# A change to a kernel

A Trainium2 kernel in raw Bass. Each change is traced through the code before it is run; then its result is given, and at the end why.

## The inputs

From the reference program:

~~~python
D_MODEL = 1024
BATCH = 1
SEQ = 256
DEPTH = 2
HEAD_DIM = 64
RET_HEADS = 4
FOX_HEADS = 4
RWKV_HEADS = 4
RET_W = RET_HEADS * HEAD_DIM
FOX_W = FOX_HEADS * HEAD_DIM
RWKV_W = RWKV_HEADS * HEAD_DIM
RET_CHUNK = 128
FOX_BLOCK = 128
ROPE_BASE = 10000.0
DECAY_LORA = 64
AAA_LORA = 64
GATE_LORA = 128
N_BRANCH = 3
D_FF = -(-(8 * D_MODEL) // (3 * 256)) * 256
NORM_EPS = 1e-6
RET_GN_EPS = 1e-5
RWKV_GN_EPS = 64e-5
RET_COLS = 4 * RET_W
FOX_COLS = 3 * FOX_W + FOX_HEADS
RWKV_COLS = 3 * RWKV_W + DECAY_LORA + AAA_LORA + GATE_LORA
GATE_COLS = N_BRANCH * D_MODEL
IN_COLS = RET_COLS + FOX_COLS + RWKV_COLS + GATE_COLS
GRID_W = 64
NQ_A = 4
NKV_A = 2
NQ_B = 4
NKV_B = 2
NH_C = 4
NQ_D = 4
NKV_D = 2
DIFF_DIM = HEAD_DIM // 2
BRANCH_W = 4 * HEAD_DIM
D_MIX = 4 * BRANCH_W
D_IN = (2 * NQ_A + 2 * NKV_A) * HEAD_DIM + (2 * NQ_B + 2 * NKV_B) * HEAD_DIM + 4 * NH_C * HEAD_DIM + (2 * NQ_D + 2 * NKV_D) * 2 * DIFF_DIM
Q_BLOCK = 128
WINDOW = 128
NA_KH = 8
NA_KW = 16
EPS = 1e-6
def setup_inputs(seed=0):
    out = dict(first_inputs(seed))
    for name, value in second_inputs(seed + 1).items():
        if name != "x":
            out[name + "_2"] = value
    return out
def setup_inputs(seed=0):
    import zlib
    import numpy as np
    out = dict(_drawn_inputs(seed))
    spreads = {}
    factors = {'ret_gn': 5.982,
     'fox_q_norm': 8.0,
     'fox_k_norm': 8.0,
     'rwkv_k_k': 8.0,
     'rwkv_k_a': 5.208,
     'rwkv_gn': 5.814,
     'norm_g_2': 6.055,
     'qn_a_2': 8.0,
     'kn_a_2': 8.0,
     'sink_b_2': 8.0,
     'rpb_c_2': 8.0,
     'lam_k1_2': 2.983,
     'lam_q2_2': 6.989,
     'lam_k2_2': 8.0,
     'subln_d_2': 8.0,
     'final_g_2': 2.783}
    for name, (base, spread) in spreads.items():
        noise = np.random.default_rng([zlib.crc32(name.encode()), seed]).standard_normal(out[name].shape)
        drawn = base * np.exp(spread * noise) if base else spread * noise
        out[name] = __import__('jax').numpy.asarray(drawn.astype(out[name].dtype))
    for name, factor in factors.items():
        out[name] = (out[name] * factor).astype(out[name].dtype)
    return out
~~~

## The kernel

This version passes the check below. Parts that the changes do not touch are left out, as marked.

~~~python
from contextlib import ExitStack
import numpy as np
import concourse.bass as bass
from concourse import mybir
F32 = mybir.dt.float32
F32R = mybir.dt.float32r
ALU = mybir.AluOpType
ACT = mybir.ActivationFunctionType
AX = mybir.AxisListType
P = 128
D = 1024
KT = D // P
S = 256
NT = S // P
DEPTH = 2
HD = 64
# ... lines 17 to 24 left out
RING = 6
# ... lines 26 to 104 left out
BRANCHES = [1, 0, 2]
# ... lines 106 to 109 left out
IN_STARTS = [RWKV0 + 256 * g for g in range(4)] + [256 * g for g in range(7)] + [GATE0 + 256 * m for m in GATE_ORDER]
TABLES = {n: v.shape[1] for n, v in constant_tables().items()}
# ... lines 112 to 118 stand in the diff
N_EARLY = sum(list(TABLES.values())[:N_EARLY])
def seen(t, causal):
    return (slice(0, P), slice(P, P + S))[t] if causal else slice(t * S, t * S + S)
def put(ap, at, n):
    dims = [list(d) for d in ap.ap]
    dims.insert(at, [0, n])
    return bass.AP(tensor=ap.tensor, offset=ap.offset, ap=dims)
class Signal:
    def __init__(self, ctx, nc, name, per, step=1, credit=0):
        self.sem = ctx.enter_context(nc.semaphore(name)) if isinstance(name, str) else name
        self.per, self.step, self.credit = per, step, credit
    def after(self, layer, k):
        return self.sem, layer * (self.per * self.step) + (k + self.credit) * self.step
# ... lines 132 to 134 left out
def build(nc, x_in, w_in, w_fox, lora_w, p_all, w_out, w_gate_up, w_down, cols, vec1, mu, w_in2, w_out2,
          vec2, rpb, tables, out):
    with ExitStack() as ctx:
        def sb(name, shape):
            return ctx.enter_context(nc.sbuf_tensor(name, shape, F32))
        def sig(name, per, step=1, credit=0):
            return Signal(ctx, nc, name, per, step, credit)
        bank = [ctx.enter_context(nc.psum_tensor(f"bank{b}", [P, 512], F32)) for b in range(8)]
# ... lines 143 to 148 left out
        ring = sb("ring", [P, RING, 2048])
# ... lines 150 to 156 left out
        table = sb("table", [P, N_TABLES])
        scratch_at = -(-nc.sbuf_base // 32) * 32
        scratch = sb("scratch", [P, 14336])
# ... lines 160 to 171 left out
        gate = arena[:, 0:6144].rearrange("p (m s) -> p m s", m=24)
# ... lines 173 to 183 left out
        root = sb("root", [P, S])
# ... lines 185 to 197 left out
        high2 = [(*in_high, in_third), (in_high[0], in_third, in_high[1])]
# ... lines 199 to 204 left out
        x_low = nc.alloc_sbuf_tensor_at("x_low", [P, KT, S], F32R, offset=x_at)
# ... lines 206 to 214 left out
        st = small[:, 16:512]
# ... lines 216 to 218 left out
        x_in_s = sig("x_first_half_in", 0, 16)
# ... lines 220 to 228 left out
        ring_in2 = [Signal(ctx, nc, ring_in[s].sem, U2[s], 16, credit=DEPTH * U1[s]) for s in range(RING)]
# ... lines 230 to 236 left out
        norms = Norm()
        in_hi = sig("in_high_done", 23)
        in_hi2 = goes_on(in_hi, G2)
# ... lines 240 to 244 left out
        first_in = sig("first_tables_in", 0, 16)
# ... lines 246 to 251 left out
        g_out = sig("g_out", 23)
# ... lines 253 to 346 left out
        gt_n = sig("gates_scaled", 6)
# ... lines 348 to 357 left out
        b_full = goes_on(g_full, G2)
        b_out = goes_on(g_out, G2)
# ... lines 360 to 370 left out
        b_mix = goes_on(rt_pc, 4)
# ... lines 372 to 377 left out
        rpb_in = sig("rpb_in", 1, 16)
# ... lines 379 to 385 stand in the diff
        r_t1, r_rot, r_t2 = (a.rearrange("p (t c) -> p t c", t=NT) for a in carve(10752, 1024, 1024, 1024))
# ... lines 387 to 390 left out
        fx, f_sp, f_c = (st[:, 400 + 8 * i:408 + 8 * i].rearrange("p (t h) -> p t h", t=NT) for i in range(3))
# ... lines 392 to 398 left out
        a_y = carve(13824, 512)[0]
        gT = a_y.rearrange("p (k s) -> p k s", k=2)
# ... lines 401 to 442 left out
        b_eg_t = carve(9728, 512)[0]
        b_t2 = carve(10240, 512)[0]
# ... lines 445 to 465 left out
        def _(sp):
            sp.dma_start(fresh[:, 0:4], x_in[:, 0:4]).then_inc(x_in_s.sem, 16)
            def load(signals, free, s, view, source):
                for f in free:
                    sp.wait_ge(*f)
                sp.dma_start(view, source).then_inc(signals[s].sem, 16)
# ... lines 472 to 475 left out
            for l in range(DEPTH):
                ll = slice(l, l + 1)
                for n in range(len(IN_STARTS)):
                    free = [g_full.after(l, n - 3)] if n >= 4 else [ffn_before(l, n)] if l else []
                    if l == 0 and n == 0:
# ... lines 481 to 484 left out
                        sp.dma_start(fresh[:, 4:8], x_in[:, 4:8]).then_inc(x_in_b.sem, 16)
# ... lines 486 to 492 left out
                    if n == 1:
                        sp.dma_start(w_f[:].rearrange("p k n -> p (k n)"), tile(w_fox[ll])).then_inc(wf_in.sem, 16)
                    if n == 4:
                        sp.dma_start(vec[:, 0:N_VEC1], vec1[ll].broadcast_to([P, N_VEC1])).then_inc(vec_in.sem, 16)
# ... lines 497 to 499 left out
                        sp.dma_start(w_mu, mu[ll].broadcast_to([P, 1024])).then_inc(mu_in.sem, 16)
# ... lines 501 to 503 left out
                for q, free in ((0, g_full.after(l, 22)), (1, g_full.after(l, 23)), (3, g_full.after(l, 23)), (2, mg.after(l, 4))):
                    s = SLOT1[26 + q]
                    load(ring_in, [free], s, ring[:, s, :], tile(w_out[ll, q]))
                def ffn_loads(it, half, free):
                    b = 3 * half
                    load(ring_in, [free[0]], b, ring[:, b, :], block_tile(w_gate_up, ll, it, 0))
                    load(ring_in, [free[1]], b + 1, ring[:, b + 1, :], block_tile(w_gate_up, ll, it, 1))
                    load(ring_in, [free[2]], b + 2, ring[:, b + 2, :], block_tile(w_down, ll, it, 0))
                def two_before(it):
                    return [w_lo[part].after(l, it - 1) for part in range(3)]
                ffn_loads(0, 0, [mg.after(l, 8), mg.after(l, 12), wo.after(l, KT)])
                ffn_loads(1, 1, [wo.after(l, KT), wo_half.after(l, 1), wo_half.after(l, 1)])
                with sp.Fori(0, FF_IT // 2 - 1) as j:
# ... lines 517 to 519 left out
            for l in range(DEPTH):
                ll = slice(l, l + 1)
                for n in range(G2):
                    if n < 4:
                        free = [ffn_before(DEPTH, n) if l == 0 else b_full.after(l - 1, G2) if n == 0 else wo2.after(l - 1, 1 + SLOT2[G2:].index(n))]
                    else:
                        free = [b_full.after(l, n - 3)]
                    load(ring_in2, free, SLOT2[n], ring[:, SLOT2[n], :], tile(w_in2[ll, n]))
                    if n == 4:
                        sp.wait_ge(*norms.summed.after(2 * DEPTH + l, 1))
                        sp.dma_start(vec[:, 0:N_VEC2], vec2[ll].broadcast_to([P, N_VEC2])).then_inc(vec2_in.sem, 16)
                    if n == 7:
                        sp.dma_start(bias_raw.rearrange("p t h r c -> p (t h r c)"), tile(rpb[ll])).then_inc(rpb_in.sem, 16)
# ... lines 533 to 542 stand in the diff
            def sum_squares(e):
                pe.wait_ge(*norms.folded.after(e, 1))
# ... lines 545 to 554 left out
            def spread_last():
                pe.wait_ge(*norms.root.after(FINAL, 1))
# ... lines 557 to 560 left out
            def split_operands(n, l=None):
                return (in_high[n % 2] if l is None else high2[l][n % 3]), in_low[n % 4]
            def token_major(w, out, t):
                for k in range(KT):
                    h = [v[:, k, t * P:(t + 1) * P] for v in (h_high, x_low)]
                    for i, (a, b) in enumerate(passes(h, [v[:, k, :] for v in w])):
                        last = mm(out, a, b, start=k == 0 and i == 0, stop=k == KT - 1 and i == 2)
                return last
            def half_pair(n, t, e, l=None, blocks=range(4)):
                w = [v[:].rearrange("p k n -> p (k n)").rearrange("p (k n) -> p k n", k=4) for v in split_operands(n, l)]
                for k in blocks:
                    c = n % 2 * 4 + k
                    if e is not None and n < 2 and t == 0 and k % 2 == 0:
                        pe.wait_ge(*norms.low.after(e, c // 2 + 1))
                    h = [v[:, c, t * P:(t + 1) * P] for v in (h_high, x_low)]
                    for i, (a, b) in enumerate(passes(h, [v[:, k, :] for v in w])):
# ... lines 577 to 583 left out
            def begin(n):
                w_high, w_low = (v[:].rearrange("p k n -> p (k n)").rearrange("p (k n) -> p k n", k=4) for v in split_operands(n))
                def part(h, w, k):
                    for t in range(NT):
                        last = mm(bank[t][:], h[:, 4 * n + k, t * P:(t + 1) * P], w[:, k, :],
                                  start=n == 0 and k == 0 and w is w_high and h is h_high, stop=n == 1 and k == 3 and w is w_low)
                    return last
                for half in range(2):
                    pe.wait_ge(*norms.high.after(0, 2 * n + half + 1))
# ... lines 593 to 599 stand in the diff
                for half in range(2):
                    pe.wait_ge(*(first_lo.after(0, n + 1) if half == 0 else in_lo.after(0, n + 1)))
                    for k in (2 * half, 2 * half + 1):
                        last = part(h_high, w_low, k)
                last.then_inc(g_full.sem, 1)
            def group(l, g):
                pe.wait_ge(*in_lo.after(l, g + 1))
                if g >= 4 and g % 2 == 0:
                    pe.wait_ge(*g_out.after(l, g - 2))
# ... lines 609 to 614 left out
            def fill(l, first, end):
                for n in range(first, end):
                    g, half, k2 = 11 + n // 4, n // 2 % 2, n % 2
                    if n % 4 == 0:
                        pe.wait_ge(*in_lo.after(l, g + 1))
                        pe.wait_ge(*g_out.after(l, 10 if g == 12 else g - 3))
                    for k in range(4 * k2, 4 * k2 + 4):
                        w = [v[:, k, half * P:(half + 1) * P] for v in split_operands(g)]
                        for i, (a, b) in enumerate(passes(w, (h_high[:, k, :], x_low[:, k, :]))):
# ... lines 624 to 935 left out
            def merge(l, i, blocks=range(4)):
# ... lines 937 to 941 left out
                for f2 in blocks:
                    n = 4 * i + f2
                    if n < 4:
                        pe.wait_ge(*g_out.after(l, 20 + n))
# ... lines 946 to 971 left out
            def ffn(l):
                e = 2 * l + 1
                def gate_up(it, half, first=False):
                    for part in range(2):
                        pe.wait_ge(*w_lo[part].after(l, it + 1))
                        w = [w_split[part][:, e, :].rearrange("p (k n) -> p k n", k=KT) for e in range(2)]
                        for f in range(2):
                            for k in range(KT):
                                if first and part == 0 and f == 0 and k % 2 == 0:
                                    pe.wait_ge(*norms.low.after(e, k // 2 + 1))
# ... lines 982 to 1018 left out
            for l in range(DEPTH):
                if l == 0:
                    begin(0)
                    begin(1)
                    pe.wait_ge(first_in.sem, 16)
# ... lines 1024 to 1104 left out
            def piece(l, n, blocks=range(KT)):
                if n >= 2 * G2:
# ... lines 1107 to 1115 left out
                    def part(m, k, a, b, stop=False):
                        return mm(bank[m // 2][:, m % 2 * S:(m % 2 + 1) * S], w[a][:, k, m * P:(m + 1) * P], m_[b][:, k, :],
                                  start=False, stop=stop)
# ... lines 1119 to 1149 left out
                if t == 1 and blocks.stop >= 4:
                    last.then_inc(b_full.sem, 1)
            def turn(l, base, jobs, ready, nready):
                pe.wait_ge(*ready.after(l, nready))
                for n, pieces in enumerate(jobs):
                    for i, piece in enumerate(pieces):
                        last = tp(bank[4 + n][:, i * P:(i + 1) * P], piece, ident)
                    last.then_inc(b_tp.sem, 1)
            def rows(n, w=HD):
                return slice(n % (P // w) * w, n % (P // w) * w + w)
# ... lines 1160 to 1163 left out
            for l in range(DEPTH):
                for n in range(10):
                    piece(l, n)
# ... lines 1167 to 1170 left out
                piece(l, 10)
                def attend(n, items, v, free, after):
                    scores, weigh, values = attention(l, att, 4 * n, 4 * n, items, 1, v, free)
# ... lines 1174 to 1181 stand in the diff
                    scores(2, 3)
                    weigh(1)
                    piece(l, p + 2)
                    values(0)
                    if n == 1:
                        piece(l, p + 3, range(2))
                    weigh(2)
                    piece(l, p + 3, range(2, 4) if n == 1 else range(KT))
# ... lines 1190 to 1192 left out
                    piece(l, p + 4)
# ... lines 1194 to 1201 left out
                piece(l, 26)
                scores(2, 3)
                weigh(0)
                piece(l, 27)
# ... lines 1206 to 1232 left out
            for t in range(NT):
                last = mm(bank[6][:, 4 * t:4 * t + 4], root[:, t * P:(t + 1) * P], tab["ones"][:, 0:4], start=True, stop=True)
# ... lines 1235 to 1237 left out
        def _(act):
            f = nc.scalar.activation
            def norm(e, source, save=None):
                for j in range(4):
# ... lines 1242 to 1244 left out
                    for k in (2 * j, 2 * j + 1):
                        last = f(h_high[:, k, :], source[:, k, :], ACT.Copy, scale=gain[:, e, k:k + 1])
# ... lines 1247 to 1250 left out
            def sums(e):
                act.wait_ge(*norms.summed.after(e, 1))
                f(sumsq, bank[4][:, 0:8].rearrange("p (t c) -> p t c", t=NT)[:, :, 0], ACT.Copy).then_inc(norms.sums.sem, 1)
            def scaled(to, source, scale):
                for t in range(NT):
                    last = f(to[:, t], source[:, t], ACT.Copy, scale=scale[:, t:t + 1])
                return last
# ... lines 1258 to 1263 stand in the diff
            def fetch_x(l, saved, back):
                act.wait_ge(*saved.after(l, 1))
                act.dma_start(x[:], x_kept).then_inc(back.sem, 16)
            def out_high(l, q, half=None):
                s = SLOT1[26 + q]
                act.wait_ge(*ring_in[s].after(l, SLOT1[:26 + q].count(s) + 1))
                c = slice(0, 2) if half is None else slice(half, half + 1)
                f(wo_high[q][:, c, :], ring[:, s, :].rearrange("p (k n) -> p k n", k=2)[:, c, :], ACT.Copy).then_inc(wo_hi.sem, 1)
            def merged_high(l, f2):
                act.wait_ge(*mg_out.after(l, 9 + f2))
                f(mT_high[:, 2 * f2:2 * f2 + 2, :], mT[:, 2 * f2:2 * f2 + 2, :], ACT.Copy).then_inc(mt_hi.sem, 1)
            def group(l, g, split=True):
# ... lines 1276 to 1280 left out
                if g == 1:
                    act.wait_ge(*norms.root.after(2 * l, 1))
                b = bank[g % 4][:].rearrange("p (t c) -> p t c", t=2)
                if g < PAIRED1:
                    if g % 2:
                        to = rw[:, :, (g - 1) * 256:(g + 1) * 256] if g < 4 else rf[:, :, (g - 5) * 256:(g - 3) * 256]
                        for t in range(NT):
                            last = f(to[:, t], bank[(g - 1 + t) % 4][:], ACT.Copy, scale=rstd_x[:, t:t + 1])
# ... lines 1289 to 1291 left out
                        last.then_inc(g_out.sem, 2)
                elif g < 11:
                    scaled(rf[:, :, (g - 4) * 256:(g - 3) * 256], b, rstd_x).then_inc(g_out.sem, 1)
                else:
                    m = 2 * GATE_ORDER[g - 11]
                    f(gate[:, m:m + 2, :], b, ACT.Copy).then_inc(g_out.sem, 1)
# ... lines 1298 to 1301 left out
            def gate_tanh(l, i):
                act.wait_ge(*gt_n.after(l, 2 * i + 2))
                g_ = gate[:, 16 - 8 * i:24 - 8 * i, :]
                f(g_, g_, ACT.Tanh, scale=0.5).then_inc(gt.sem, 1)
            def y_copy(l, b, tp_s, to, from_bank, done, scale=1.0):
                act.wait_ge(*tp_s.after(l, b + 1))
                f(to, from_bank[:].rearrange("p (c s) -> p c s", c=2), ACT.Copy, scale=scale).then_inc(done.sem, 1)
            def attention(l, a, i0, b0, comps, source, causal=False, sink=False):
                def exps(n):
# ... lines 1311 to 1321 left out
                    if sink:
                        last = f(st[:, 204 + 2 * n:206 + 2 * n], nmax[:, (i0 + n) * 2:(i0 + n) * 2 + 2], ACT.Exp, bias=v2("sink")[:, n:n + 1])
                    last.then_inc(a.ex.sem, 1)
                def copy(h):
                    act.wait_ge(*a.tp.after(l, b0 + h + 1))
                    w = seen(1, causal).stop
# ... lines 1328 to 1334 stand in the diff
            def first_high(j):
                act.wait_ge((x_in_s, x_in_b)[j // 2].sem, 16)
                for k in (2 * j, 2 * j + 1):
                    last = f(h_high[:, k, :], fresh[:, k, :], ACT.Copy, scale=gain[:, 0, k:k + 1])
# ... lines 1339 to 1341 left out
            first = ring[:, 0, :].rearrange("p (k n) -> p k n", k=KT)
            act.wait_ge(*ring_in[0].after(0, 1))
            f(in_high[0][:, 4:8, :], first[:, 4:8, :], ACT.Copy).then_inc(in_hi.sem, 1)
            first_high(2)
            first_high(3)
            second = ring[:, 1, :].rearrange("p (k n) -> p k n", k=KT)
            act.wait_ge(second_half_in.sem, 16)
            f(in_high[1][:, 0:4, :], second[:, 0:4, :], ACT.Copy).then_inc(second_hi.sem, 1)
            act.wait_ge(*ring_in[1].after(0, 1))
            f(in_high[1][:, 4:8, :], second[:, 4:8, :], ACT.Copy).then_inc(in_hi.sem, 1)
# ... lines 1352 to 1354 left out
            for l in range(DEPTH):
# ... lines 1356 to 1358 left out
                f(f_parts, bank[6][:, 0:S], ACT.Copy).then_inc(f_parted.sem, 1)
# ... lines 1360 to 1378 left out
                f(w_g, bank[4][:], ACT.Copy).then_inc(rl_g.sem, 1)
# ... lines 1380 to 1386 left out
                f(w_f3[:, 0:16], bank[6][:, 0:16], ACT.Copy).then_inc(rw_fc.sem, 1)
# ... lines 1388 to 1408 left out
                exps, copy = attention(l, fox, 0, 0, 1, lambda n: a_s[:, n % 2, :], causal=True)
# ... lines 1410 to 1420 left out
                f(yT[:, 1], bank[7][:].rearrange("p (c s) -> p c s", c=2), ACT.Copy, scale=0.5).then_inc(y_T.sem, 1)
                y_copy(l, 0, y_tp, yT[:, 0], bank[6], y_T, 0.25)
                for t in range(NT):
                    for i, to in enumerate((m_art, m_bk)):
                        act.wait_ge(*rt_tp.after(l, 2 * t + i + 1))
                        f(to[t], bank[4 + 2 * t + i][:].rearrange("p (a b s) -> p a b s", a=2, b=2), ACT.Copy).then_inc(rt_T.sem, 1)
# ... lines 1427 to 1477 left out
                def high(part, it, half, use, used=None, pair=None):
                    act.wait_ge(*ring_in[3 * half + part].after(l, use + (FFN_BASE[3 * half + part] + 1)))
                    if used is not None:
                        act.wait_ge(*used)
                    f(w_split[part if pair is None else pair][:, 0, :], ring[:, 3 * half + part, :], ACT.Copy).then_inc(w_hi[part].sem, 1)
# ... lines 1483 to 1511 left out
            def pair_out(l, g):
                act.wait_ge(*b_full.after(l, g + 2))
# ... lines 1514 to 1516 left out
            def next_high(l, g):
                act.wait_ge(*b_full.after(l, g + 1))
                in_split2(l, g + 3)
# ... lines 1520 to 1528 left out
            for l in range(DEPTH):
# ... lines 1530 to 1534 left out
                act.wait_ge(*norms.root.after(2 * DEPTH + l, 1))
                pair_out(l, 0)
                act.wait_ge(*b_ss.after(l, 1))
                f(st[:, 112:124], st[:, 100:112], ACT.Sqrt, scale=1.0 / HD, bias=eps6).then_inc(b_rs.sem, 1)
                next_high(l, 2)
                act.wait_ge(*b_lam.after(l, 1))
                f(st[:, 200:202], st[:, 200:202], ACT.Exp).then_inc(b_lame.sem, 1)
# ... lines 1542 to 1547 left out
                def out_high(q):
                    s = SLOT2[G2 + q]
                    act.wait_ge(*ring_in2[s].after(l, SLOT2[:G2 + q].count(s) + 1))
                    f(o2_high[q][:], ring[:, s, :].rearrange("p (k n) -> p k n", k=2), ACT.Copy).then_inc(o2_hi.sem, 1)
                def mixed_high(n):
                    act.wait_ge(*b_mT.after(l, n + 1))
                    f(mix_high[n][:], mixT[n], ACT.Copy).then_inc(mx_hi.sem, 1)
# ... lines 1555 to 1558 left out
                exps, copy = attention(l, att, 0, 0, 1, lambda n: bank[4 + n % 2])
# ... lines 1560 to 1563 left out
                next_high(l, 5)
                copy(0)
                copy(1)
                exps(2)
                exps(3)
                copy(2)
                next_high(l, 6)
                copy(3)
# ... lines 1572 to 1575 left out
                exps, copy = attention(l, att, 4, 4, 1, lambda n: a_s[:, n % 2, :], sink=True)
# ... lines 1577 to 1579 left out
                copy(0)
                copy(1)
                mixed_high(0)
                next_high(l, 7)
# ... lines 1584 to 1591 stand in the diff
                act.wait_ge(*b_out.after(l, 10))
                gate_sigmoid(l, 2304)
                act.wait_ge(*bias_ok.after(l, 2))
                out_high(0)
                exps, copy = attention(l, att, 8, 8, 1, lambda n: a_s[:, n % 2, :])
# ... lines 1597 to 1600 left out
                copy(0)
                copy(1)
# ... lines 1603 to 1605 left out
                copy(2)
                copy(3)
                turned(l, 6, 256, 32 ** -0.5)
                out_high(1)
                act.wait_ge(*b_full.after(l, G2))
                scaled(z2[:, :, (G2 - 1) * 256:G2 * 256], bank[(G2 - 1) % 4][:].rearrange("p (t c) -> p t c", t=2), rstd_x)\
                    .then_inc(b_out.sem, 1)
                fetch_x(l, x_saved2, x_back2)
                mixed_high(2)
# ... lines 1615 to 1633 stand in the diff
                f(b_t2, bank[7][:], ACT.Square).then_inc(b_lame.sem, 1)
                act.wait_ge(*b_dss.after(l, 1))
                f(st[:, 236:244], st[:, 228:236], ACT.Sqrt, scale=1.0 / HD, bias=eps6).then_inc(b_drs.sem, 1)
                if l + 1 < DEPTH:
                    in_split2(l + 1, 0)
                y_copy(l, 3, b_mtp, mix_high[3][:], bank[7], mx_hi, 0.5)
                if l + 1 < DEPTH:
                    act.wait_ge(*wo2.after(l, 3))
                    in_split2(l + 1, 1)
                if l + 1 < DEPTH:
                    norm(2 * DEPTH + l + 1, fresh, x_saved2)
                else:
# ... lines 1646 to 1649 left out
                    f(root[:], bank[4][:, 0:S], ACT.Copy).then_inc(last_parted.sem, 1)
                    act.wait_ge(*norms.summed.after(FINAL, 1))
                    f(sumsq, bank[6][:, 0:8].rearrange("p (t c) -> p t c", t=NT)[:, :, 0], ACT.Sqrt, scale=1.0 / (32 * D), bias=eps6)\
                        .then_inc(norms.sums.sem, 1)
# ... lines 1654 to 1660 stand in the diff
            tt, ts, cp, red = nc.vector.tensor_tensor, nc.vector.tensor_scalar, nc.vector.tensor_copy, nc.vector.tensor_reduce
            stt, rec = nc.vector.scalar_tensor_tensor, nc.vector.reciprocal
            fence = dve.drain
            def norm(e, add, source, low):
                def low_part(j):
                    dve.wait_ge(*norms.high.after(e, j + 1))
                    for k in (2 * j, 2 * j + 1):
                        last = stt(low[:, k, :], source[:, k, :], gain[:, e, k:k + 1], h_high[:, k, :].bitcast(F32),
                                   ALU.mult, ALU.subtract)
                    last.then_inc(norms.low.sem, 1)
                for j in range(4):
                    add(j)
                    if j and low is not None:
                        low_part(j - 1)
                if low is not None:
# ... lines 1676 to 1683 left out
            def diagonal(e):
                dve.wait_ge(*norms.root.after(e, 1))
# ... lines 1686 to 1688 left out
            def spread(e):
                dve.wait_ge(*norms.spread.after(SPREADS.index(e), 1))
                cp(root[:], bank[5][:, 0:S]).then_inc(norms.spread_out.sem, 1)
                fence()
            def in_split2(l, n):
                dve.wait_ge(*in_hi2.after(l, n + 1))
                tt(in_low[n % 4][:], ring[:, n % 4, :].rearrange("p (k n) -> p k n", k=KT), high2[l][n % 3][:].bitcast(F32),
                   ALU.subtract).then_inc(in_lo2.sem, 1)
            def half_split2(l, n, half):
                dve.wait_ge(*in_hi2.after(l, n + 1))
# ... lines 1699 to 1710 left out
            def in_split(l, n, high, low):
                dve.wait_ge(*high.after(l, n + 1))
                tt(in_low[n % 4][:], ring[:, n % 4, :].rearrange("p (k n) -> p k n", k=KT), in_high[n % 2][:].bitcast(F32),
                   ALU.subtract).then_inc(low.sem, 1)
# ... lines 1715 to 1815 left out
            def first_low_part(j):
# ... lines 1817 to 1819 left out
                last.then_inc(norms.low.sem, 1)
# ... lines 1821 to 1834 left out
            for l in range(DEPTH):
                fold(2 * l)
                dve.wait_ge(*wf_in.after(l, 1))
                tt(w_f32[:, :, 0:NH], w_f[:], put(gain[:, 2 * l, :], 2, NH), ALU.mult).then_inc(f_gain.sem, 1)
                in_split(l, 2, in_hi, in_lo)
                if l == 0:
                    dve.wait_ge(first_in.sem, 16)
# ... lines 1842 to 1844 left out
                def projected_low(i):
                    dve.wait_ge(*g_out.after(l, 2 * i + 2))
# ... lines 1847 to 1890 left out
                dve.wait_ge(*g_out.after(l, 6))
# ... lines 1892 to 1897 left out
                for i, (to, n) in enumerate(((w_lw, "w0"), (w_a, "a0"))):
                    dve.wait_ge(*rl_mm.after(l, i + 1))
                    tt(rows4(to), rows4(bank[6 + i][:]), put(v1(n), 1, NT), ALU.add).then_inc(rl_z.sem, 1)
# ... lines 1901 to 1934 left out
                dve.wait_ge(*g_out.after(l, 10))
                fq = rf[:, :, FOX0:FOX0 + 2 * W4]
                head_sums(heads(rows4(f_n)), heads(fq), st[:, 0:16].rearrange("p (t h) -> p t h", t=NT)).then_inc(fox_ss.sem, 1)
# ... lines 1938 to 1952 left out
                y8, c8 = bank[4][:].rearrange("p (g c) -> p g c", c=HD), r_c.rearrange("p (g c) -> p g c", c=HD)
# ... lines 1954 to 1959 left out
                head_sums(r_y.rearrange("p (g c) -> p g c", c=HD), c8, st[:, 32:40]).then_inc(ret_var.sem, 1)
# ... lines 1961 to 1970 left out
                attention(l, fox, 0, 4, 1, lambda n: tab["causal"], causal=True, between={3: lambda: half_split(l, 14, 0)},
                          splits={3: lambda l: half_split(l, 14, 1)})
# ... lines 1973 to 1978 left out
                def merged(n):
# ... lines 1980 to 1985 left out
                    g_, acc = (gate[:, 8 * c + 2 * f2:8 * c + 2 * f2 + 2, :] for c in (b, BRANCHES[0]))
                    if i == 0:
                        stt(g_, g_, 1.0, src, ALU.add, ALU.mult).then_inc(mg_out.sem, 1)
# ... lines 1989 to 2061 left out
                def variance(t):
                    head_sums(w_c2.rearrange("p (h c) -> p h c", h=NH), heads_of(t), st[:, 88 + 8 * t:92 + 8 * t]).then_inc(rt_ysq.sem, 1)
                def third_gates():
                    dve.wait_ge(*g_out.after(l, 23))
                    for half in range(2):
                        g_ = gate[:, 4 * half:4 * half + 4, :]
                        tt(g_, g_, put(root[:], 1, 4), ALU.mult).then_inc(gt_n.sem, 1)
# ... lines 2069 to 2112 left out
                def low(part, it, half, pair=None):
                    dve.wait_ge(*w_hi[part].after(l, it + 1))
                    w = w_split[part if pair is None else pair]
                    tt(w[:, 1, :], ring[:, 3 * half + part, :], w[:, 0, :].bitcast(F32), ALU.subtract)\
                        .then_inc(w_lo[part].sem, 1)
# ... lines 2118 to 2177 left out
                norm(2 * l + 2, fed, fresh, x_low)
            for l in range(DEPTH):
                for n in range(1 if l else 2, 3):
                    in_split2(l, n)
                fold(2 * DEPTH + l)
                for n in range(3, 5):
                    in_split2(l, n)
                def qk6(c0):
                    return z2[:, :, c0:c0 + 384].rearrange("p t (h c) -> p t h c", c=HD)
                def silu_gate(l, n, c0):
                    dve.wait_ge(*b_eg.after(l, n))
                    return stt(rows4(b_eg_t), rows4(b_eg_t), 1.0, z2[:, :, c0:c0 + W4], ALU.add, ALU.mult)
                def gate_ready(l, n, c0):
                    silu_gate(l, n, c0).then_inc(b_mix.sem, 1)
# ... lines 2192 to 2198 left out
                def out_low(q, k):
                    dve.wait_ge(*o2_hi.after(l, q + 1))
                    tt(o2_low[q][:, k], ring[:, SLOT2[G2 + q], k * D:(k + 1) * D], o2_high[q][:, k].bitcast(F32), ALU.subtract)\
                        .then_inc(o2_lo.sem, 1)
# ... lines 2203 to 2211 stand in the diff
                head_sums(q_t1, qk6(0), a12).then_inc(b_ss.sem, 1)
                dve.wait_ge(*vec2_in.after(l, 1))
                q0, k0 = VEC2["lam_q1"][0], VEC2["lam_k1"][0]
                tt(st[:, 260:324], vec[:, q0:q0 + 64], vec[:, k0:k0 + 64], ALU.mult)
                fence()
                red(st[:, 200:202], st[:, 260:324].rearrange("p (a c) -> p a c", a=2), AX.X, ALU.add).then_inc(b_lam.sem, 1)
                ts(st[:, 330:394], v2("subln"), v2("one_less"), None, ALU.mult)
                dve.wait_ge(*b_rs.after(l, 1))
                rec(st[:, 112:124], st[:, 112:124])
                fence()
                tt(q_rot, qk6(0), put(st[:, 112:124].rearrange("p (t h) -> p t h", t=NT), 3, HD), ALU.mult)
                fence()
                for h0, h1, n in ((0, 4, "qn_a"), (4, 6, "kn_a")):
                    tt(q_rot[:, :, h0:h1, :], q_rot[:, :, h0:h1, :], put(put(v2(n), 1, h1 - h0), 1, NT), ALU.mult)
                fence()
                rope(q_rot, q_t1, q_t2, q_rot, 6, "axial", 16).then_inc(b_rot.sem, 1)
                for n in range(5, 7):
                    in_split2(l, n)
                gate_ready(l, 1, 512)
                attention(l, att, 0, 4, 1, None, splits={1: lambda l: in_split2(l, 7)})
                dve.wait_ge(*b_out.after(l, 6))
                rope(q_rot, q_t1, q_t2, qk6(768), 6, "full", 32).then_inc(b_rot.sem, 1)
                in_split2(l, 8)
                dve.wait_ge(*b_lame.after(l, 1))
                tt(nlam, st[:, 201:202], st[:, 200:201], ALU.subtract)
                fence()
# ... lines 2238 to 2246 stand in the diff
                gate_ready(l, 3, 2304)
                dve.wait_ge(*bias_ok.after(l, 2))
                attention(l, att, 8, 4, 1, lambda n: bias[:, :, n, :],
                          splits={1: lambda l: (in_split2(l, 12), mixed_low(1))})
                dve.wait_ge(*b_out.after(l, 12))
                rope(q_rot, q_t1, q_t2, qk6(2560), 6, "half", 16).then_inc(b_rot.sem, 1)
# ... lines 2253 to 2259 left out
                attention(l, att, 12, 8, 2, None, splits={1: lambda l: mixed_low(2), 5: lambda l: out_low(2, 1), 7: lambda l: out_low(3, 1)},
                          mixing={5: lambda l: out_low(2, 0), 7: lambda l: out_low(3, 0)})
                silu_gate(l, 4, 3072)
                fence()
# ... lines 2264 to 2277 stand in the diff
                    .then_inc(mx_lo.sem, 1)
                next_half(0, 1)
                dve.wait_ge(*x_back2.after(l, 1))
                def mixed2(j):
                    dve.wait_ge(*wo2_end.after(l, j + 1))
                    k = slice(2 * j, 2 * j + 2)
                    tt(fresh[:, k, :], x[:, k, :], bank[j][:].rearrange("p (f s) -> p f s", f=2), ALU.add)\
                        .then_inc(x_ready.sem, 1)
                if l + 1 < DEPTH:
                    norm(2 * DEPTH + l + 1, mixed2, fresh, x_low)
# ... lines 2288 to 2290 left out
                for k in (2 * j, 2 * j + 1):
                    ts(x_gained[:, k, :], fresh[:, k, :], gain[:, FINAL, k:k + 1], None, ALU.mult)
# ... lines 2293 to 2299 stand in the diff
            def inverse_root(out_, sums, scale, bias, done):
                n = sums.shape[1]
# ... lines 2302 to 2304 left out
                    pool.drain()
                nc.gpsimd.tensor_tensor(out_, sums, minus_half.broadcast_to([P, n]), ALU.pow).then_inc(done.sem, 1)
# ... lines 2307 to 2312 stand in the diff
            norm(0)
            pool.dma_start(table[:, N_SHIFT:N_EARLY], tables[:, N_SHIFT:N_EARLY]).then_inc(consts_in.sem, 16)
            pool.wait_ge(zeroed.sem, 3)
            for l in range(DEPTH):
                pool.wait_ge(*rk_ss.after(l, 1))
                inverse_root(st[:, 56:64], st[:, 48:56], None, None, rk_rs)
                if l == 0:
                    pool.dma_start(table[:, N_EARLY:], tables[:, N_EARLY:]).then_inc(late_in.sem, 16)
                pool.wait_ge(*fox_ss.after(l, 1))
                inverse_root(st[:, 16:32], st[:, 0:16], 1.0 / HD, 1e-6, fox_rstd)
                pool.wait_ge(*ret_var.after(l, 1))
                inverse_root(st[:, 40:48], st[:, 32:40], 1.0 / HD, 1e-5, ret_rstd)
                def out_low(q, half, hi):
                    pool.wait_ge(*wo_hi.after(l, hi))
                    for c in (slice(0, D // 2), slice(D // 2, D)):
# ... lines 2328 to 2337 stand in the diff
                gate_scale(0)
# ... lines 2339 to 2347 left out
            for l in range(DEPTH):
                pool.wait_ge(late_in.sem, 16)
                pool.wait_ge(*rpb_in.after(l, 1))
                pool.wait_ge(*b_mix.after(l, 2))
                for t in range(NT):
                    nc.gpsimd.tensor_tensor(bias[:, t].rearrange("p h (r c) -> p h r c", r=4), bias_raw[:, t],
                                            put(near[:, t], 1, NH), ALU.add).then_inc(bias_ok.sem, 1)
# ... lines 2355 to 2361 stand in the diff
    from concourse.bass_utils import run_bass_kernel_spmd
# ... lines 2363 to 2366 left out
    for i, n in enumerate(("rwkv_w2", "rwkv_a2", "rwkv_g2")):
# ... lines 2368 to 2421 left out
~~~

## The check

Each version is built for the chip and then run in the instruction-level simulator with its race detector on. The run must end, and the outputs must be finite and agree with the reference within bounds. A version can fail by a data race, a semaphore race, a deadlock, NaN or inf, wrong values, a read of memory that it has not written, or a refusal by the build. The simulator fills memory that was never written with NaN and refuses most reads of bytes that still belong to an earlier tile. The race detector takes semaphore waits and drains, with what follows from them, as order. Queue order serves between TensorE's matmuls and transposes, except in the row-tile case below; on another engine it does not order a compute instruction's write after an earlier compute instruction's read, whatever the distance. It also counts as data races, when nothing orders them, two engines on one PSUM bank and 32-partition quadrant, reads included; two matmuls from different row tiles of one tiling mode into one bank and quadrant; and two Pool instructions in which different Q7 cores both read or both write the same 16 partitions, the cores being counted from each operand's start partition. A wait on an engine's compute instruction covers its earlier compute instructions. Most reads of SBUF or PSUM bytes last written under another tensor's name are refused, padding included.

## Change 1, to the kernel above

~~~diff
--- before.py
+++ after.py
@@ -112,7 +112,7 @@
 N_TABLES = sum(TABLES.values())
 SPREADS = [*range(2 * DEPTH)]
 PAIRED1, PAIRED2 = 10, 12
-OUT_PIECES = ((0, 3), (3, 6), (6, 8))
+OUT_PIECES = ((0, 2), (2, 4), (4, 6), (6, 8))
 N_FIRST = TABLES["ident"] + TABLES["eps"] + TABLES["ones"] + TABLES["part"]
 N_SHIFT = N_FIRST + TABLES["dshift"] + TABLES["carry"]
 N_EARLY = list(TABLES).index("decay")
@@ -379,7 +379,7 @@
         bias_ok = sig("bias_ok", 2)
         wo2 = sig("wo2_full", 3)
         wo2_end = goes_on(ff_end, 4)
-        fin = sig("fin", 2)
+        fin = sig("fin", 3)
         last_part, last_parted, last_root, fin_pool, spread_two = (goes_on(s, 1) for s in (f_part, f_parted, f_gain, fox_sp, fox_aug))
         passed = sig("passed", 0)
         out_done = sig("out_done", 0, 16)
@@ -533,10 +533,10 @@
                 for q, n in enumerate((10, 11, 12, 12)):
                     s = SLOT2[G2 + q]
                     load(ring_in2, [b_full.after(l, n)], s, ring[:, s, :], tile(w_out2[ll, q]))
-            for i, (k0, k1) in enumerate(OUT_PIECES[:2]):
+            for i, (k0, k1) in enumerate(OUT_PIECES[:3]):
                 sp.wait_ge(*fin.after(0, i + 1))
                 sp.dma_start(out[:, k0:k1], squares[:, k0:k1]).then_inc(out_done.sem, 16)
-            sp.wait_ge(out_done.sem, 48)
+            sp.wait_ge(out_done.sem, 64)
         @block.tensor
         def _(pe):
             mm, tp = nc.tensor.matmul, nc.tensor.transpose
@@ -593,7 +593,11 @@
                     pe.wait_ge(*((first_hi, second_hi)[n].after(0, 1) if half == 0 else in_hi.after(0, n + 1)))
                     for k in (2 * half, 2 * half + 1):
                         part(h_high, w_high, k)
-                for half in range(2):
+                    if n == 0:
+                        pe.wait_ge(*norms.low.after(0, half + 1))
+                        for k in (2 * half, 2 * half + 1):
+                            part(x_low, w_high, k)
+                for half in range(2 if n else 0):
                     pe.wait_ge(*norms.low.after(0, 2 * n + half + 1))
                     for k in (2 * half, 2 * half + 1):
                         part(x_low, w_high, k)
@@ -1174,8 +1178,11 @@
                     p = 11 + 5 * n
                     pe.wait_ge(*b_qk.after(l, 2 * n + 2))
                     scores(0, 1)
-                    piece(l, p)
+                    if n == 2:
+                        piece(l, p)
                     y_transposes(l, n, b_eg_t, b_mix, n + 1, b_mtp, bank[6])
+                    if n < 2:
+                        piece(l, p)
                     piece(l, p + 1)
                     pe.wait_ge(*b_gT.after(l, n + 1))
                     weigh(0)
@@ -1258,6 +1265,12 @@
             def in_split2(l, n):
                 act.wait_ge(*ring_in2[n % 4].after(l, n // 4 + 1))
                 f(high2[l][n % 3][:], ring[:, n % 4, :].rearrange("p (k n) -> p k n", k=KT), ACT.Copy).then_inc(in_hi2.sem, 1)
+            def half_high2(l, n, half):
+                act.wait_ge(*ring_in2[n % 4].after(l, n // 4 + 1))
+                c = slice(4 * half, 4 * half + 4)
+                last = f(high2[l][n % 3][:, c, :], ring[:, n % 4, :].rearrange("p (k n) -> p k n", k=KT)[:, c, :], ACT.Copy)
+                if half:
+                    last.then_inc(in_hi2.sem, 1)
             def in_split(l, n, slots, done):
                 act.wait_ge(*slots[n % 4].after(l, n // 4 + 1))
                 f(in_high[n % 2][:], ring[:, n % 4, :].rearrange("p (k n) -> p k n", k=KT), ACT.Copy).then_inc(done.sem, 1)
@@ -1328,7 +1341,6 @@
                     f(a_pt[:, h % 2, 0:w], bank[6][:, 0:w], ACT.Copy).then_inc(a.pt.sem, 1)
                 return exps, copy
             act.dma_start(gain[:], cols).then_inc(gains_in.sem, 16)
-            act.dma_start(table[:, 0:N_FIRST], tables[:, 0:N_FIRST]).then_inc(first_in.sem, 16)
             act.wait_ge(zeroed.sem, 1)
             f(small[:, 10:11], zeros[:, 0:1].bitcast(F32), ACT.Copy)
             act.wait_ge(gains_in.sem, 16)
@@ -1584,8 +1596,10 @@
                 exps(2)
                 exps(3)
                 copy(2)
-                next_high(l, 8)
+                act.wait_ge(*b_full.after(l, 9))
+                half_high2(l, 11, 0)
                 copy(3)
+                half_high2(l, 11, 1)
                 turned(l, 4, 512, qs)
                 pair_out(l, 8)
                 next_high(l, 9)
@@ -1615,19 +1629,19 @@
                 exps, copy = attention(l, att, 12, 12, 2, lambda n: bank[4 + n % 2])
                 exps(0)
                 exps(1)
+                copy(0)
                 exps(2)
                 exps(3)
-                copy(0)
                 out_high(2)
+                copy(1)
                 exps(4)
                 exps(5)
-                copy(1)
                 gate_sigmoid(l, 3072)
                 act.wait_ge(*wo2.after(l, 1))
                 out_high(3)
+                copy(2)
                 exps(6)
                 exps(7)
-                copy(2)
                 f(small[:, 9:10], eps6, ACT.Sqrt)
                 copy(3)
                 act.wait_ge(*att.y.after(l, 4))
@@ -1654,7 +1668,7 @@
                     act.wait_ge(*spread_two.after(0, 1))
                     f(root[:], bank[7][:, 0:S], ACT.Copy).then_inc(last_root.sem, 1)
                     act.wait_ge(*fin_pool.after(0, 1))
-                    k0, k1 = OUT_PIECES[2]
+                    k0, k1 = OUT_PIECES[3]
                     act.dma_start(out[:, k0:k1], squares[:, k0:k1]).then_inc(out_done.sem, 16)
         @block.vector
         def _(dve):
@@ -2203,9 +2217,6 @@
                 def out_lows(q):
                     for k in range(2):
                         out_low(q, k)
-                def gated():
-                    fence()
-                    tt(a_y, a_y, b_eg_t, ALU.mult).then_inc(b_mix.sem, 1)
                 dve.wait_ge(*b_out.after(l, 2))
                 dve.wait_ge(*x_saved2.after(l, 1))
                 a12 = st[:, 100:112].rearrange("p (t h) -> p t h", t=NT)
@@ -2238,9 +2249,10 @@
                 tt(nlam, nlam, v2("lam_init"), ALU.subtract)
                 gated_turned(0)
                 gate_ready(l, 2, 1280)
+                in_split2(l, 9)
                 window = tab["window"].rearrange("p (t s) -> p t s", t=NT)
                 attention(l, att, 4, 4, 1, lambda n: window, sink=True,
-                          splits={1: lambda l: in_split2(l, 9), 3: lambda l: in_split2(l, 10)})
+                          splits={3: lambda l: in_split2(l, 10)})
                 in_split2(l, 11)
                 gated_turned(1)
                 mixed_low(0)
@@ -2264,14 +2276,14 @@
                 g8 = b_eg_t.rearrange("p (g c) -> p g c", c=HD)
                 tt(g8, g8, put(st[:, 330:394], 1, 8), ALU.mult)
                 dve.wait_ge(*att.y.after(l, 4))
-                y8, t8, o8 = (v.rearrange("p (g c) -> p g c", c=HD) for v in (a_y, b_t2, bank[7][:]))
+                y8, t8 = (v.rearrange("p (g c) -> p g c", c=HD) for v in (a_y, b_t2))
                 dve.wait_ge(*b_lame.after(l, 2))
                 red(st[:, 228:236], t8, AX.X, ALU.add).then_inc(b_dss.sem, 1)
+                tt(a_y, bank[7][:], b_eg_t, ALU.mult)
                 dve.wait_ge(*b_drs.after(l, 1))
                 rec(st[:, 236:244], st[:, 236:244])
                 fence()
-                tt(y8, o8, put(st[:, 236:244], 2, HD), ALU.mult)
-                gated()
+                tt(y8, y8, put(st[:, 236:244], 2, HD), ALU.mult).then_inc(b_mix.sem, 1)
                 next_half(0, 0)
                 dve.wait_ge(*mx_hi.after(l, 4))
                 stt(mix_low[3][:], bank[7][:].rearrange("p (k s) -> p k s", k=2), 0.5, mix_high[3][:].bitcast(F32), ALU.mult, ALU.subtract)\
@@ -2293,7 +2305,7 @@
             dve.wait_ge(*norms.sums.after(FINAL, 1))
             rec(rstd_x, sumsq).then_inc(norms.root.sem, 1)
             dve.wait_ge(*norms.spread.after(len(SPREADS), 1))
-            for k0, k1 in OUT_PIECES[:2]:
+            for k0, k1 in OUT_PIECES[:3]:
                 tt(squares[:, k0:k1, :], x_gained[:, k0:k1, :], put(bank[5][:, 0:S], 1, k1 - k0), ALU.mult).then_inc(fin.sem, 1)
         @block.gpsimd
         def _(pool):
@@ -2307,6 +2319,8 @@
             def norm(e):
                 pool.wait_ge(*norms.sums.after(e, 1))
                 inverse_root(rstd_x, sumsq, 1.0 / D, 1e-6, norms.root)
+            pool.wait_ge(x_in_s.sem, 16)
+            pool.dma_start(table[:, 0:N_FIRST], tables[:, 0:N_FIRST]).then_inc(first_in.sem, 16)
             pool.wait_ge(ring_in[1].sem, 16)
             pool.dma_start(table[:, N_FIRST:N_SHIFT], tables[:, N_FIRST:N_SHIFT]).then_inc(shift_in.sem, 16)
             pool.wait_ge(first_in.sem, 16)
@@ -2328,10 +2342,12 @@
                         nc.gpsimd.tensor_tensor(wo_low[q][:, half, c], ring[:, SLOT1[26 + q], half * D + c.start:half * D + c.stop],
                                                 wo_high[q][:, half, c].bitcast(F32), ALU.subtract).then_inc(wo_lo_p.sem, 1)
                 def gate_scale(i):
-                    pool.wait_ge(*g_out.after(l, 15 + 4 * i))
-                    for half in range(2):
-                        g_ = gate[:, 16 - 8 * i + 4 * half:20 - 8 * i + 4 * half, :]
-                        nc.gpsimd.tensor_tensor(g_, g_, put(root[:], 1, 4), ALU.mult).then_inc(gt_n.sem, 1)
+                    for q in range(4):
+                        pool.wait_ge(*g_out.after(l, 12 + 4 * i + q))
+                        g_ = gate[:, 16 - 8 * i + 2 * q:18 - 8 * i + 2 * q, :]
+                        last = nc.gpsimd.tensor_tensor(g_, g_, put(root[:], 1, 2), ALU.mult)
+                        if q % 2:
+                            last.then_inc(gt_n.sem, 1)
                 def variance_root(t):
                     pool.wait_ge(*rt_ysq.after(l, t + 1))
                     inverse_root(st[:, 72 + 8 * t:76 + 8 * t], st[:, 88 + 8 * t:92 + 8 * t], 1.0 / HD, 64e-5, rt_yrs)
@@ -2355,7 +2371,7 @@
                 if l + 1 < DEPTH:
                     norm(2 * DEPTH + l + 1)
             pool.wait_ge(*last_root.after(0, 1))
-            k0, k1 = OUT_PIECES[2]
+            k0, k1 = OUT_PIECES[3]
             nc.gpsimd.tensor_tensor(squares[:, k0:k1, :], x_gained[:, k0:k1, :], put(root[:], 1, k1 - k0), ALU.mult).then_inc(fin_pool.sem, 1)
 def kernel(**inputs):
     import concourse.bacc as bacc
~~~

### Trace

1. The diff, hunk by hunk.
- `OUT_PIECES` has four pieces; `fin` per 3; SP stores three pieces and waits for `out_done` 64; ACT stores piece 3; DVE scales pieces 0-2; Pool scales piece 3.
- PE `begin(0)`: the `x_low`×`w_high` terms move into the first `half` loop (banks 0, 1).
- PE `attend`: for n<2, `y_transposes` (bank 6, `b_mix`, `b_mtp`) goes ahead of `piece(l, p)`.
- ACT `half_high2` is added, and `next_high(l, 8)` becomes two halves around `copy(3)`.
- The load of `table[:, 0:N_FIRST]` goes from the ACT queue to the Pool queue behind `x_in_s`.
- ACT, last attention: each `copy(h)` goes earlier among the `exps`.
- DVE: `gated` goes; `in_split2(l, 9)` goes before the second attention; the final normalisation of branch D becomes `tt(a_y, bank[7][:], b_eg_t)` before `rec`, then `tt(y8, y8, ...)`.
- Pool `gate_scale`: four steps of two rows each, `gt_n` on odd q.

2. Output pieces. Do the counts agree? SP waits for `fin` 1, 2, 3, and DVE's loop over `OUT_PIECES[:3]` gives three. DMA increments are 3×16 on SP plus 16 on ACT = 64, the value waited for. Pieces 0:2, 2:4, 4:6, 6:8 cover k 0..7 once. ACT's store of 6:8 waits for `fin_pool`, which Pool raises on that write. Agreed.

3. `begin`. For n=0, half 0: high parts k=0,1, then the wait `norms.low.after(0, 1)`, then low parts k=0,1; half 1 waits for 2 and does k=2,3. DVE's low part j writes k=2j, 2j+1, so the count matches the slice. The start flag fires once per bank at the first k=0 high-by-high matmul, still the first; `stop` needs n=1. For n=1 the later loop keeps its two trips and waits 3 and 4. `range(2 if n else 0)` skips n=0, so nothing is added twice. DVE's opening order is partly left out; the printed lines show no dependence of its low parts on PE.

4. `y_transposes` first. n=0: p=11, so piece 11 (group 5, t=1, which raises `b_full` to 6) now follows the wait for `b_mix` 1. DVE raises that by `gate_ready(l, 1, 512)`, placed before its first attention, after `in_split2(l, 6)`, whose ACT side needs `b_full` 4. Pieces 0-9 already give 5. The printed ACT wait for 6, `next_high(l, 5)`, lies after the attention setup; the ACT lines that hold the gate sigmoid are left out. n=1: piece 16 has t=0 and raises no `b_full`, so moving it withholds no signal. Bank 6 is free through the `b_qk` 2n+2 wait ahead of the scores. No cycle is seen.

5. `half_high2`. n=11 uses slot 3 and `high2[l][2]`, with the same waits as `next_high(l, 8)` (`b_full` 9, reached by piece 17). Columns 0:4 and 4:8 cover KT. Only half 1 increments, and a wait on it covers the earlier ACT instruction. `in_hi2` still rises once per group.

6. `in_split2(l, 9)` early. It waits for `in_hi2` 10, from ACT's `next_high(l, 6)` in the first attention, which needs `b_full` 7 (piece 13). It writes `in_low[1]`, last read by group 5; that chain through `b_full` 7 orders the write after those reads. DVE has already passed `gated_turned(0)`, so no new stall forms.

7. Table load on Pool. It starts after `x_in_s`, which SP raises unconditionally at its beginning. Signal and bytes are unchanged, and PE waits for `first_in` before its first printed use. Any ACT reader of these columns in left-out lines cannot be examined.

8. ACT order in the last attention. `copy(0)` waits for `weigh(0)`. PE issues `weigh(0)` after `scores(2, 3)`, and those scores need banks released by `exps(0)` and `exps(1)`, already issued. For `copy(1)` the needed exponentials 2 and 3 are issued, and for `copy(2)` 4 and 5. Whether DVE's mixing lags one pair is in left-out lines; the printed ones force no cycle.

9. `gate_scale`. i=0 waits for `g_out` 12, 13, 14, 15 and scales rows 16:18 to 22:24; i=1 waits for 16..19 and rows 8:16. Two `gt_n` increments per call, as before. `GATE_ORDER` is left out; each group's rows are right if it runs upward inside a branch. Each odd-q increment covers the even-q instruction.

10. The branch-D tail on DVE. Printed order now: `silu_gate(l, 4, 3072)`, `fence()`, `tt(g8, g8, put(st[:, 330:394], 1, 8), ALU.mult)`, `dve.wait_ge(*att.y.after(l, 4))`, `dve.wait_ge(*b_lame.after(l, 2))`, `red(st[:, 228:236], t8, ...)`, `tt(a_y, bank[7][:], b_eg_t, ALU.mult)`.

`g8` is a view of `b_eg_t`, so the first `tt` writes all 512 columns and the last reads them. What orders the read after the write? The first `fence()` precedes the write, and the next one follows `rec`, after the read. In the old text `b_eg_t` was read after that write only in `gated()`, behind two fences.

11. Could the two waits supply that order? The `g8` instruction has no `then_inc`, and no DVE increment lies between it and the `b_eg_t` read except `b_dss` on `red`, which DVE itself does not wait for there. `att.y` 4 comes from PE's last values, fed by DVE work issued before `silu_gate`. `b_lame` 2 comes from ACT's Square of bank 7 into `b_t2`, which rests on that same PE signal. Neither chain can contain completion of the `g8` write. The intervening `red` touches other bytes and is no drain. The Trainium skill's VectorE page states that the pipeline flush does not make a same-engine read-after-write safe and that a semaphore is needed. It does report that one intervening op removed the stale read on silicon, but the check counts only waits and drains as order.

12. The rest of that tail. `bank[7]` is the only PSUM input of the new `tt`, and ACT's Square has finished through `b_lame` 2. The `a_y` write is ordered before the second `tt` by the fence after `rec`. The product is the same with factors reordered, and `b_mix` still gets its fourth increment.

13. Weighing. Counts, slots and signals elsewhere agree; the left-out ACT and DVE lines leave a small deadlock doubt in steps 4 and 8. The one fault followed through is the unfenced read of `b_eg_t` after `tt(g8, ...)`, present on every schedule in both layers. The forecast is a data race report on `b_eg_t` within the Vector engine.

Verdict before the run: it fails with a data race (chance of passing: 11 in 100).

### Result

The version failed with a data race.

~~~text
RaceCondition: Single-core race (core 0)
READ(scratch) without proper synchronization with prior op WRITE(scratch) which is DVE instruction #899, but this READ is only synchronized with DVE instructions through #898.
Prior Instruction I-10268 : DVE TensorTensor out=[dt.float32@scratch_set+9728:[[14336, 128], [1, 512]]] in=[dt.float32@scratch_set+9728:[[14336, 128], [1, 512]], dt.float32@small_set+346:[[512, 128], [0, 8], [1, 64]]] op=AluOpType.mult 
Current Instruction I-10272 : DVE TensorTensor out=[dt.float32@scratch_set+13824:[[14336, 128], [1, 512]]] in=[dt.float32@bank7_set:[[512, 128], [1, 512]], dt.float32@scratch_set+9728:[[14336, 128], [1, 512]]] op=AluOpType.mult 
~~~

## Why change 1 failed

Another version passed the same check. Against the failing version:

~~~diff
--- before.py
+++ after.py
@@ -2279,6 +2279,7 @@
                 y8, t8 = (v.rearrange("p (g c) -> p g c", c=HD) for v in (a_y, b_t2))
                 dve.wait_ge(*b_lame.after(l, 2))
                 red(st[:, 228:236], t8, AX.X, ALU.add).then_inc(b_dss.sem, 1)
+                fence()
                 tt(a_y, bank[7][:], b_eg_t, ALU.mult)
                 dve.wait_ge(*b_drs.after(l, 1))
                 rec(st[:, 236:244], st[:, 236:244])
~~~

The message pairs two DVE instructions. I-10268 is `tt(g8, g8, put(st[:, 330:394], 1, 8), ALU.mult)`: `g8` is a view of `b_eg_t`, the 512 columns of scratch at 9728, and `st` column 330 is `small` column 346. I-10272 is the new `tt(a_y, bank[7][:], b_eg_t, ALU.mult)`, which writes scratch 13824 and reads those 512 columns.

Between them stand waits on `att.y` and `b_lame` and a `red` on other bytes. The `g8` write carries no `then_inc`, and neither wait comes from a chain that includes its completion, so the read is ordered only through instruction #898 while the write is #899. After that write, the old text read `b_eg_t` only inside `gated()`, behind the `fence()` after `rec` and its own `fence()`; the change moved the read ahead of both.

The repair's one added line, `fence()` (`dve.drain`) after `red`, stands between write and read and orders them: a cure.

The deciding rule is the check's statement that waits and drains count as order; the VectorE page agrees that the pipeline flush does not make a same-engine read-after-write safe. That page also reports that one intervening DVE op removed the stale read in its measurement, and `red` is such an op, so harm on a chip is not settled (not run).

The trace in hindsight. The forecast was right, by the right cause: steps 10 and 11 named the write, the read and the missing drain, and the message reports that pair. One phrase in step 1 is false: not each `copy(h)` goes earlier, since `copy(3)` stays after `exps(7)`; nothing in the forecast rests on it. Steps 3, 4, 7, 8 and 9 rested partly on left-out lines (DVE's opening order, the gate sigmoid, ACT readers of the table, DVE's mixing, `GATE_ORDER`). The repaired version keeps all those edits and passes, which settles these doubts, the deadlock doubt of steps 4 and 8 included, for the simulator.

To carry over. When a VectorE read is moved earlier to fill a wait, check that a drain, or a wait that follows from the write, still stands between it and the last VectorE write of the same bytes; an unrelated instruction between them gives the race detector no order.
